# A change to a kernel

A Trainium2 kernel in Tile. Each change is traced through the code before it is run; then its result is given, and at the end why.

## The inputs

From the reference program:

~~~python
D_MODEL = 1024
BATCH = 1
SEQ = 128
DEPTH = 2
DEC_BATCH = 1
DEC_SEQ = 512
PAST_LEN = 128
GRID_W = 64
D_MIX = D_MODEL
W_SSM = D_MIX // 4
W_SWA = D_MIX // 4
W_AX = D_MIX // 4
W_FNET = D_MIX - W_SSM - W_SWA - W_AX
HEAD_DIM = 64
N_Q_HEADS = W_SWA // HEAD_DIM
N_KV_HEADS = 2
Q_PER_KV = N_Q_HEADS // N_KV_HEADS
KV_W = N_KV_HEADS * HEAD_DIM
SSM_GROUP = 16
N_SSM_GROUPS = W_SSM // SSM_GROUP
SSM_STATE = 64
WINDOW = 128
Q_BLOCK = 128
ROPE_BASE = 10000.0
D_FF = 2816
N_MOD = 9
EPS = 1e-6
P_IN = W_SSM + W_SWA + 2 * KV_W + W_AX + 2 * KV_W + W_FNET
kernel_name = "hybrid_diffusion_parallel_heads_step"
~~~

The reference program's inputs, by name, type and shape:

~~~text
x_prompt: float32 [1, 128, 1024]
x_sample: float32 [1, 512, 1024]
cache_swa_kv: float32 [1, 2, 2, 128, 2, 64]
cache_axial_kv: float32 [1, 2, 2, 128, 2, 64]
state_ssm: float32 [1, 2, 2, 16, 64, 2]
c: float32 [1, 1024]
c_ctx: float32 [1024]
w_mod: float32 [2, 1024, 9216]
b_mod: float32 [2, 9216]
norm_ffn1: float32 [2, 1024]
norm_mix: float32 [2, 1024]
norm_ffn2: float32 [2, 1024]
ffn1_w_gate: float32 [2, 1024, 2816]
ffn1_w_up: float32 [2, 1024, 2816]
ffn1_w_down: float32 [2, 2816, 1024]
ffn2_w_gate: float32 [2, 1024, 2816]
ffn2_w_up: float32 [2, 1024, 2816]
ffn2_w_down: float32 [2, 2816, 1024]
w_in: float32 [2, 1024, 1536]
w_out: float32 [2, 1024, 1024]
ssm_lambda_re: float32 [2, 2, 16, 64]
ssm_lambda_im: float32 [2, 2, 16, 64]
ssm_b_re: float32 [2, 2, 16, 64, 16]
ssm_b_im: float32 [2, 2, 16, 64, 16]
ssm_c_re: float32 [2, 2, 16, 16, 64]
ssm_c_im: float32 [2, 2, 16, 16, 64]
ssm_log_dt: float32 [2, 2, 16]
ssm_d: float32 [2, 256]
ssm_w_glu: float32 [2, 256, 256]
ssm_b_glu: float32 [2, 256]
swa_sink: float32 [2, 4]
ax_q_norm: float32 [2, 64]
ax_k_norm: float32 [2, 64]
fnet_w: float32 [2, 256, 256]
fnet_b: float32 [2, 256]
final_norm: float32 [1024]
~~~

## The kernel

This version passes the check below. Parts that the changes do not touch are left out, as marked.

~~~python
import math
from contextlib import ExitStack
from itertools import chain
import numpy as np
import concourse.bass as bass
import concourse.tile as tile
from concourse import mybir
F32 = mybir.dt.float32
F32R = mybir.dt.float32r
BF16 = mybir.dt.bfloat16
AF = mybir.ActivationFunctionType
OP = mybir.AluOpType
AX = mybir.AxisListType
P = 128
D = 1024
DB = 8
NCTX = 128
NLAT = 512
NTOK = 640
# ... lines 20 to 24 left out
RING = 6
RING_A = 2
HALVES = ((0, 256), (256, 384))
CHUNKS = ((0, 4), (4, 6), (10, 6), (16, 6))
CHUNKS4 = ((0, 4), (4, 4), (8, 2), (10, 4), (14, 4), (18, 4))
T_SUM = 2300
T_BC = 3900
LEAD = 2
# ... lines 33 to 38 stand in the diff
E_F32 = float(np.float32(math.e))
E_DELTA = math.e / E_F32 - 1.0
MAGIC = 12582912.0
def _consts():
# ... lines 43 to 58 left out
    cl, sl = dft(512, 258)
    c["k_dftl"] = np.stack([cl, sl]).reshape(2, 4, 128, 258).transpose(2, 0, 1, 3).copy()
# ... lines 61 to 64 left out
    c["k_dfth"] = ch.reshape(2, 2, 128, 256).transpose(2, 0, 1, 3).copy()
    inv = np.float32(10000.0) ** (-np.arange(16, dtype=np.float32) / np.float32(16))
    rows = np.repeat(np.arange(8), 64).astype(np.float32)
    cols = np.tile(np.arange(64), 8).astype(np.float32)
    a = np.concatenate([rows[:, None] * inv, cols[:, None] * inv], axis=-1).astype(np.float32)
# ... lines 70 to 74 left out
class Net:
    def __init__(self, tc, a, depth=DEPTH, dump=None):
# ... lines 77 to 83 left out
        self.wq = []
        self.raw = {}
        self.ready = {}
        self.i_use = 0
        self.i_prep = 0
        self.slabs = []
        self.i_load = 0
        self.slab_left = {}
        self.side = []
        self.job = None
# ... lines 94 to 99 stand in the diff
        self.m_use = 0
        self.mslab = {}
        self.mod_bufs = 4
# ... lines 103 to 108 left out
    def pool(self, name, bufs=1, **kw):
        return self.es.enter_context(self.tc.tile_pool(name=name, bufs=bufs, reuse_waits="tile", **kw))
    def b(self, shape, dt=F32, name="b"):
        return self.ps.tile(shape, dt, tag="b", bufs=4, name=name)
    def d2(self, name="d2"):
        return self.ps.tile([P, 2, 512], F32, tag="d", bufs=2, name=name)
    def t(self, n=384, name="t", dt=F32):
        return self.tmp.tile([P, n], dt, tag="t", bufs=5, name=name)
    def evac(self, out, in_):
        self.n_act ^= 1
        if self.n_act:
            self.nc.scalar.activation(out, in_, AF.Copy)
        else:
            self.nc.vector.tensor_copy(out, in_)
    def add_slab(self, src, pieces):
        sid = len(self.slabs)
        self.slabs.append(src)
        self.slab_left[sid] = len(pieces)
# ... lines 127 to 136 stand in the diff
            v = t[:, 0:n_el]
            if len(shape) == 3:
                v = v.rearrange("p (k n) -> p k n", k=shape[1])
# ... lines 140 to 146 stand in the diff
        while self.i_prep < min(n, len(self.wq), self.limit):
            sid, f = self.wq[self.i_prep]
# ... lines 149 to 155 stand in the diff
            lo = pool.tile([P, 1024], F32R, tag=f"l{sl}", name="wlo")
            hv = hi[:, 0:k * w].rearrange("p (k n) -> p k n", k=k)
            lv = lo[:, 0:k * w].rearrange("p (k n) -> p k n", k=k)
            self.nc.scalar.activation(hv, v, AF.Copy)
            self.nc.vector.tensor_tensor(lv, v, hv, op=OP.subtract)
            self.ready[self.i_prep] = (hv, lv)
            self.slab_left[sid] -= 1
            if self.slab_left[sid] == 0:
                self.raw.pop(sid)
            self.load_upto(sid + self.raw_bufs)
            self.i_prep += 1
    def w(self, ahead=2):
        i = self.i_use
        self.i_use += 1
        self.prep_to(i + 1 + ahead)
        return self.ready.pop(i)
    def later(self, ns, f):
        self.side.append([ns, f])
    def tick(self, ns):
# ... lines 175 to 180 left out
        if self.job is not None:
            self.job_ns -= ns
            if self.job_ns <= 0:
                self.job_ns = 2500
                if next(self.job, "end") == "end":
# ... lines 186 to 198 left out
    def mm3(self, out, pairs):
        n = len(pairs)
        for i, (wh, wl, xh, xl) in enumerate(pairs):
            self.nc.tensor.matmul(out, wh, xh, start=(i == 0), stop=False)
            self.nc.tensor.matmul(out, wh, xl, start=False, stop=False)
            self.nc.tensor.matmul(out, wl, xh, start=False, stop=(i == n - 1))
        w = out.shape[-1]
        self.tick(n * 3 * (w * 0.417 + 2.5))
    def setup(self):
# ... lines 208 to 211 left out
        self.rawp = self.pool("rawp", bufs=3)
        self.raw_bufs = 3
        self.ps = self.pool("ps", space=bass.MemoryType.PSUM)
# ... lines 215 to 230 left out
        V = self.t(P, "V")
# ... lines 232 to 234 left out
        def rows(key, src, n):
            nonlocal r
            nc.sync.dma_start(out=V[r:r + n, :], in_=src)
            self.vrow[key] = r
            r += n
# ... lines 240 to 249 left out
        pv = self.b([P, 4, P], name="pv")
# ... lines 251 to 257 left out
        self.cs = per.tile([P, DB, 32], F32, name="cs")
# ... lines 259 to 267 left out
        self.G = {}
# ... lines 269 to 301 left out
    def mod_to(self, n, ns=None):
# ... lines 303 to 308 left out
        while self.m_use < n:
            self.mod_step()
    def mod_fin(self, l, gi, ev):
# ... lines 312 to 315 left out
        src = pt.rearrange("p s (t m) -> p t s m", t=4)
        dst = self.modT[l][:, gi * 8:gi * 8 + 8, :].rearrange("p (t s) v -> p t s v", t=4)
        bias = self.bmod[:, l, gi * 8:gi * 8 + 8].rearrange("p (t s) -> p t s", t=4)
        for v in range(2):
            nc.vector.tensor_tensor(dst[:, :, :, v], src[:, :, :, v], bias, op=OP.add)
        self.mod_done(l, gi)
    def mod_done(self, l, gi):
        nc = self.nc
        m = self.modT[l]
        def make_a(j, nm):
            A = self.per.tile([P, DB, 2], F32, name=f"A{j}", tag=f"A{j}", bufs=2)
# ... lines 327 to 329 left out
            nc.vector.scalar_tensor_tensor(A, sc, 1.0, nv[:, :, None].to_broadcast([P, DB, 2]),
                                           op0=OP.add, op1=OP.mult)
            self.A[l, j] = A
        def make_g(j, f):
            G = self.per.tile([P, DB, 2], F32, name=f"G{j}", tag=f"G{j}", bufs=2)
            nc.vector.tensor_scalar(G, m[:, 8 * (3 * j + 2):8 * (3 * j + 3), :], f, None, op0=OP.mult)
            self.G[l, j] = G
# ... lines 337 to 341 left out
    def load_x(self):
        nc, a = self.nc, self.a
        self.rs_tok = self.per.tile([P, 5], F32, name="rs_in", tag="rst", bufs=2)
# ... lines 345 to 351 stand in the diff
            c0 = (i * P) - HALVES[half][0]
            for q in range(2):
                pt = self.b([P, 4, P], name="xT")
                for s in range(4):
                    nc.tensor.transpose(pt[:, s, :], xt[:, (4 * q + s) * P:(4 * q + s + 1) * P], self.ident)
                self.evac(self.hT[half][:, 4 * q:4 * q + 4, c0:c0 + P], pt)
        self.rstd_from(ss, 0, 5)
    def rstd_from(self, ss, c0, n):
        nc = self.nc
        ms = self.per.tile([P, 5], F32, name="ms", tag="ms", bufs=2)
        nc.vector.tensor_scalar(ms[:, 0:n], ss[:, c0:c0 + n], 1.0 / D, EPS, op0=OP.mult, op1=OP.add)
        nc.gpsimd.tensor_tensor(self.rs_tok[:, c0:c0 + n], ms[:, 0:n], self.mhalf.to_broadcast([P, n]), op=OP.pow)
    def norm_bc(self, half):
        nc = self.nc
        c0, w = HALVES[half]
        n = w // P
        dg = self.t(w, "diag")
        for i in range(n):
            nc.vector.tensor_scalar(dg[:, i * P:(i + 1) * P], self.ident, self.rs_tok[:, c0 // P + i:c0 // P + i + 1],
# ... lines 371 to 376 left out
    def x_tiles(self, half):
        w = HALVES[half][1]
        return (self.xp.tile([P, DB, w], F32R, name=f"xh{half}", tag=f"xh{half}"),
                self.xp.tile([P, DB, w], F32R, name=f"xl{half}", tag=f"xl{half}"))
    def x_prep(self, half, l, j, rb):
        nc = self.nc
        c0, w = HALVES[half]
        xh, xl = self.x_tiles(half)
        A = self.A[l, j]
        B = self.modT[l][:, 24 * j:24 * j + 8, :]
        parts = ((0, 128, 0), (128, 256, 1)) if half == 0 else ((0, 384, 1),)
        for k in range(DB):
# ... lines 389 to 411 left out
    def sq_sum(self, half):
        nc = self.nc
        c0, w = HALVES[half]
# ... lines 415 to 422 left out
    def residual(self, half, k, y, G):
        nc = self.nc
        parts = ((0, 128, 0), (128, 256, 1)) if half == 0 else ((0, 384, 1),)
        for s, e, v in parts:
            h = self.hT[half][:, k, s:e]
            nc.vector.scalar_tensor_tensor(h, y[:, s:e], G[:, k, v:v + 1], h, op0=OP.mult, op1=OP.add)
# ... lines 429 to 435 left out
    def ffn_specs(self, l, nm, chunks):
        a = self.a
        wg, wu, wd = a[f"{nm}_w_gate"][l], a[f"{nm}_w_up"][l], a[f"{nm}_w_down"][l]
        def slab(w, f0, n):
            src = w[:, f0 * P:(f0 + n) * P].rearrange("(k p) f -> p k f", p=P)
            return src, [P, DB, n * P]
        sl = {}
        for c0, n in chunks:
# ... lines 444 to 451 left out
            for dp in range(4):
                src = wd[c0 * P:(c0 + n) * P, dp * 256:(dp + 1) * 256].rearrange("(f p) d -> p f d", p=P)
                self.add_slab((src, [P, n, 256]), [(lambda v: v[:, :, 0:P]), (lambda v: v[:, :, P:2 * P])])
    def ffn(self, l, j, nxt, chunks):
        nc = self.nc
        hps = ExitStack()
        hp = hps.enter_context(self.tc.tile_pool(name="hp", bufs=1, reuse_waits="tile"))
        nf = max(n for _, n in chunks)
        for ci, (c0, n) in enumerate(chunks):
            hh = [hp.tile([P, nf, w], F32R, name=f"hh{i}", tag=f"hh{i}") for i, (_, w) in enumerate(HALVES)]
            hl = [hp.tile([P, nf, w], F32R, name=f"hl{i}", tag=f"hl{i}") for i, (_, w) in enumerate(HALVES)]
            def gate_up(f, half, wts):
                w = HALVES[half][1]
# ... lines 465 to 470 left out
                xh, xl = self.x[half]
                for o, (wh, wl) in ((g, wts[0]), (u, wts[1])):
                    self.mm3(o, [(wh[:, k, :], wl[:, k, :], xh[:, k, :], xl[:, k, :]) for k in range(DB)])
# ... lines 474 to 477 left out
                nc.scalar.activation(hh[half][:, f, :], hx[:, 0:w], AF.Copy)
                nc.vector.tensor_tensor(hl[half][:, f, :], hx[:, 0:w], hh[half][:, f, :], op=OP.subtract)
            lead = LEAD if ci == 0 else 1
            f = 0
            while f < n:
                grp = [f + i for i in range(lead if f == 0 else 1)]
                wts = {}
                for half in range(2):
                    for ff in grp:
                        if half == 0:
                            wts[ff] = [self.w(self.ahead), self.w(self.ahead)]
# ... lines 489 to 504 stand in the diff
    def open_modp(self, bufs):
        self.mod_bufs = bufs
        self.e_mod, self.modp = self.open_pool("modp")
    def ssm_tables(self, pro, l):
        nc, a = self.nc, self.a
        V, G, A = nc.vector, nc.gpsimd, nc.scalar
        N = NG
        R = 2 * NG
        lamn = self.t(P, "lamn")
        for ri, nm in enumerate(("ssm_lambda_re", "ssm_lambda_im")):
            nc.sync.dma_start(out=lamn[ri * NG:(ri + 1) * NG, 0:P].rearrange("g (d p) -> g d p", d=2),
                              in_=a[nm][l].rearrange("d g p -> g d p"))
        ldt = pro.tile([P, NG], F32, name="ldt")
        s = a["ssm_log_dt"]
        for d in range(2):
# ... lines 520 to 528 stand in the diff
        for ri, nm in enumerate(("ssm_c_re", "ssm_c_im")):
            for gh in range(2):
                nc.sync.dma_start(out=cnv[:, ri, gh, :].rearrange("q (d p) -> q d p", d=2),
# ... lines 532 to 541 left out
        yield
        pl = self.b([P, 512], name="pl")
        nc.tensor.transpose(pl[:, 0:R], lamn[0:R, 0:P], self.ident[0:R, 0:R])
# ... lines 545 to 551 stand in the diff
        A.activation(bT.rearrange("p c r -> p (c r)"), pb, AF.Copy)
        cT = pro.tile([P, 2, NG, 16], F32, name="cT")
        pc = self.b([P, 4, P], name="pc")
        for ri in range(2):
            for gh in range(2):
                nc.tensor.transpose(pc[:, 2 * ri + gh, :], cnv[:, ri, gh, :], self.ident)
        A.activation(cT.rearrange("p r g c -> p (r g c)"), pc.rearrange("p a b -> p (a b)"), AF.Copy)
        cnt = [0]
        def T():
            cnt[0] += 1
            return pro.tile([P, NG], F32, name=f"z{cnt[0]}")
# ... lines 563 to 572 left out
        def pow_e(x):
            G.tensor_tensor(zp, self.ecol.to_broadcast([P, N]), x, op=OP.pow)
# ... lines 575 to 578 left out
        yield
# ... lines 580 to 586 left out
        c1 = 1.5703125
# ... lines 588 to 599 left out
        cs = ts(T(), r2, 2.443315711809948e-05, -1.388731625493765e-03, OP.mult, OP.add)
# ... lines 601 to 618 left out
        cv = tt(m3, m3, m2, OP.add)
# ... lines 620 to 677 left out
        for ri in range(2):
# ... lines 679 to 705 left out
        for qd in range(4):
# ... lines 707 to 750 left out
            for t in range(4):
                src = zs[32 * t:32 * t + 16, 0:240]
                src = bass.AP(tensor=src.tensor, offset=src.offset + 112, ap=[list(src.ap[0]), [-16, 8], [1, P]])
# ... lines 754 to 761 left out
        for c0 in (256, 768):
# ... lines 763 to 765 left out
    def proj_tile(self, ti, ws, kper, n, evac, between=None):
        nc = self.nc
        half = 0 if ti < 2 else 1
        c0 = ti * P - HALVES[half][0]
        if self.x[half] is None:
            self.flush()
        xh, xl = self.x[half]
        ps = self.b([P, 512], name="pj")
# ... lines 774 to 782 left out
    def proj_u(self, l):
# ... lines 784 to 788 left out
        for half, (c0, w) in enumerate(HALVES):
            if self.x[half] is None:
                self.flush()
            xh, xl = self.x[half]
# ... lines 793 to 801 left out
            if half == 1:
# ... lines 803 to 805 left out
                self.U = self.pp.tile([P, NG, NCK], F32, name="U", tag="U")
# ... lines 807 to 809 left out
    def proj(self, c, ti, ws):
        def evac(ps):
            self.evac(self.Pt[c][:, ti, 0:256].rearrange("p (g k d) -> p k g d", g=2, k=2),
                      ps[:, 0:256].rearrange("p (k g d) -> p k g d", g=2, k=2))
            self.evac(self.Pt[c][:, ti, 256:512], ps[:, 256:512])
        self.proj_tile(ti, ws, 2, 512, evac)
    def ssm_init(self, l):
# ... lines 817 to 822 left out
        for ri in range(2):
            nc.tensor.transpose(pz[:, ri * NG:(ri + 1) * NG], snv[:, :, ri], self.ident[0:NG, 0:NG])
        ee = self.pp.tile([P, NSLOT, 2, NG], F32, name="ee", tag="ee")
        self.ee = ee
# ... lines 827 to 832 left out
    def ssm_e(self, l):
        nc = self.nc
        ee, U = self.ee, self.U
# ... lines 836 to 857 left out
    def ssm_scan(self, l):
        ee = self.ee
        w = self.wscan[l]
        eng = self.nc.gpsimd
        for s in range(1, 65):
            if s <= 16:
                x, pv, n = ee[:, s:s + 18:17], ee[:, s - 1:s + 17:17], 2
            else:
                x, pv, n = ee[:, 17 + s:18 + s], ee[:, 16 + s:17 + s], 1
# ... lines 867 to 873 left out
    def ssm_y(self, l, mx):
        nc, a = self.nc, self.a
        ee = self.ee
        wg = mx.tile([P, 2, 256], F32, name="wg", tag="wg")
# ... lines 878 to 883 left out
        sx = mx.tile([P, 2, NG, NCK], F32, name="Sx", tag="sx")
# ... lines 885 to 898 left out
        for ri in range(2):
# ... lines 900 to 941 left out
        yield
        yield
        r0 = self.vrow["b_glu"] + 2 * l
        hb = self.per.tile([P, 2], F32, name="hb", tag="hb", bufs=2)
        nc.vector.tensor_scalar(hb, self.vec[:, r0:r0 + 2], 0.5, None, op0=OP.mult)
        for m in range(2):
            for half, (c0, w) in enumerate(HALVES):
                pz = self.b([P, 512], name="pz")
                for blk in range(2):
                    nc.tensor.matmul(pz[:, 0:w], wg[:, blk, m * P:(m + 1) * P], gl[:, blk, c0:c0 + w],
# ... lines 952 to 954 left out
                t2 = self.t(w, "gy")
                nc.vector.tensor_scalar(t2[:, 0:w], gl[:, m, c0:c0 + w], 0.5, None, op0=OP.mult)
                nc.vector.scalar_tensor_tensor(t1[:, 0:w], t1[:, 0:w], 1.0, t2[:, 0:w], op0=OP.add, op1=OP.mult)
                self.split(t1[:, 0:w], m, c0, w)
                yield
    def merged_tiles(self):
        self.mg = [self.x_tiles(h) for h in range(2)]
    def split(self, src, blk, c0, w, bias=None):
        nc = self.nc
        for half, (h0, hw) in enumerate(HALVES):
            s, e = max(c0, h0), min(c0 + w, h0 + hw)
            if s >= e:
                continue
            hi = self.mg[half][0][:, blk, s - h0:e - h0]
            lo = self.mg[half][1][:, blk, s - h0:e - h0]
            v = src[:, s - c0:e - c0]
            if bias is None:
                nc.scalar.activation(hi, v, AF.Copy)
                nc.vector.tensor_tensor(lo, v, hi, op=OP.subtract)
# ... lines 974 to 994 stand in the diff
            for cb in range(2):
                ps = self.b([P, 512], name="f1")
                c = slice(cb * P, (cb + 1) * P)
                nc.tensor.matmul(ps[:, 0:66], u[:, 0, c], dc[:, cs, :], start=True, stop=True)
                for kb in range(4):
                    nc.tensor.matmul(ps[:, 66:FC], u[:, 1 + kb, c], dl[:, cs, kb, :], start=(kb == 0), stop=(kb == 3))
                self.evac(ab[:, cs, cb, :], ps[:, 0:FC])
                yield
        f = mx.tile([P, 2, NTOK], F32, name="ff", tag="ff")
        for mb in range(2):
            pq = []
            for cs in (1, 0):
                ps = self.b([P, 512], name="f2")
                for cb in range(2):
                    nc.tensor.matmul(ps[:, 0:FC], dh[:, cs, cb, mb * P:(mb + 1) * P], ab[:, cs, cb, :],
                                     start=(cb == 0), stop=(cb == 1))
                pq.append(ps)
            q = self.t(FC, "fq")
            nc.scalar.activation(q[:, 0:FC], pq[0][:, 0:FC], AF.Copy)
            p = pq[1]
            fm = f[:, mb]
            nc.vector.tensor_tensor(fm[:, 0:65], p[:, 0:65], q[:, 0:65], op=OP.subtract)
            nc.vector.tensor_tensor(fm[:, 65:128], p[:, 63:0:-1], q[:, 63:0:-1], op=OP.add)
            nc.vector.tensor_tensor(fm[:, 128:385], p[:, 66:323], q[:, 66:323], op=OP.subtract)
            nc.vector.tensor_tensor(fm[:, 385:640], p[:, 321:66:-1], q[:, 321:66:-1], op=OP.add)
            yield
        r0 = self.vrow["fnet_b"] + 2 * l
        for nb in range(2):
            for half, (c0, w) in enumerate(HALVES):
                ps = self.b([P, 512], name="f3")
                for mb in range(2):
                    nc.tensor.matmul(ps[:, 0:w], fw[:, mb, nb * P:(nb + 1) * P], f[:, mb, c0:c0 + w],
                                     start=(mb == 0), stop=(mb == 1))
                self.split(ps[:, 0:w], 6 + nb, c0, w, bias=self.vec[:, r0 + nb:r0 + nb + 1])
                yield
    def rope_tile(self, X, qr, ti):
# ... lines 1031 to 1049 left out
    def ax_norm(self, l):
        nc, a = self.nc, self.a
        gn = self.tmp.tile([P, 6, 64], F32, name="gn", tag="sq1", bufs=1)
        for h0, n, nm in ((0, 4, "ax_q_norm"), (4, 2, "ax_k_norm")):
            s = a[nm]
            nc.sync.dma_start(out=gn[:, h0:h0 + n, :],
                              in_=bass.AP(tensor=s.tensor, offset=s.offset + l * 64, ap=[[0, P], [0, n], [1, 64]]))
        ss = self.axss
        X = self.Pt[2]
        nc.vector.tensor_scalar(ss, ss, 1.0 / 64.0, EPS, op0=OP.mult, op1=OP.add)
        sv = ss.rearrange("p t h -> p (t h)")
        nc.gpsimd.tensor_tensor(sv, sv, self.mhalf.to_broadcast([P, 30]), op=OP.pow)
        yield
        yield
        for ti in range(5):
            x = X[:, ti, 0:384].rearrange("p (h d) -> p h d", d=64)
            nc.vector.tensor_tensor(x, x, ss[:, ti, :, None].to_broadcast([P, 6, 64]), op=OP.mult)
            nc.vector.tensor_tensor(x, x, gn, op=OP.mult)
            if ti == 0:
                self.kv_out(X, "new_axial_kv", l)
            else:
                self.rope_tile(X, self.qr[1], ti - 1)
            yield
# ... lines 1073 to 1078 left out
        v = self.pp.tile([P, P], F32, name="cv", tag=tag)
# ... lines 1080 to 1085 left out
    def qk_T(self, X, qr, ck, qt):
        nc = self.nc
        qv = X[:, :, 0:256].rearrange("p t (g x) -> p t g x", g=2)
        qw = qr.rearrange("p t (g x) -> p t g x", g=2)
        def put(i, srcs):
            pt = self.b([P, 4, P], name="qkT")
            for n, s in enumerate(srcs):
                nc.tensor.transpose(pt[:, n, :], s, self.ident)
            self.evac(qt[i].rearrange("p a b -> p (a b)"), pt.rearrange("p a b -> p (a b)"))
        put(0, [qw[:, t, 0] for t in range(4)])
        yield
        put(2, [X[:, 1 + t, 256:384] for t in range(4)])
        yield
        put(5, [qv[:, 0, 0], qv[:, 0, 1], X[:, 0, 256:384], ck])
        yield
        put(3, [qv[:, 1 + t, 0] for t in range(4)])
        yield
        put(1, [qw[:, t, 1] for t in range(4)])
        yield
        put(4, [qv[:, 1 + t, 1] for t in range(4)])
        yield
    def att_ctx(self, X, qt, blk0, mx, sink=None):
        nc = self.nc
        S = self.d2("Sc")[:, :, 0:256].rearrange("p k (g x) -> p k g x", g=2)
        for kv in range(2):
            pr = slice(kv * 64, kv * 64 + 64)
            for g in range(2):
                nc.tensor.matmul(S[:, kv, g, :], qt[5][pr, g, :], qt[5][pr, 2, :], start=True, stop=True)
        st = mx.tile([P, 4, 4], F32, name="stc", tag="stc", bufs=2)
        m, nb, su, es = (st[:, i, :] for i in range(4))
        nc.vector.tensor_reduce(m.rearrange("p (k g) -> p k g", k=2), S, axis=AX.X, op=OP.max)
        if sink is not None:
            nc.vector.tensor_tensor(m, m, sink[1], op=OP.max)
        nc.vector.tensor_scalar(nb, m, -0.125, None, op0=OP.mult)
        ex = self.t(512, "exc")
        for h in range(4):
            nc.scalar.activation(ex[:, h * P:(h + 1) * P], S[:, h // 2, h % 2, :], AF.Exp, bias=nb[:, h:h + 1],
                                 scale=0.125, accum_out=su[:, h:h + 1])
        if sink is not None:
            nc.vector.tensor_tensor(es, sink[0], nb, op=OP.add)
            nc.scalar.activation(es, es, AF.Exp)
        yield
        if sink is not None:
            nc.vector.tensor_tensor(su, su, es, op=OP.add)
        nc.vector.reciprocal(su, su)
        exv = ex.rearrange("p (h k) -> p h k", h=4)
        nc.vector.tensor_tensor(exv, exv, su[:, :, None].to_broadcast([P, 4, P]), op=OP.mult)
        yield
        T = self.b([P, 4, P], name="Tc")
        for h in range(4):
            nc.tensor.transpose(T[:, h, :], exv[:, h, :], self.ident)
        pc = self.t(512, "ptc")
        self.evac(pc, T.rearrange("p a b -> p (a b)"))
        yield
        O = self.b([P, 2, P], name="Oc")
        for kv in range(2):
            for g in range(2):
                h = 2 * kv + g
                nc.tensor.matmul(O[64 * g:64 * g + 64, kv, :], X[:, 0, 384 + kv * 64:448 + kv * 64],
                                 pc[:, h * P:(h + 1) * P], start=True, stop=True, skip_group_check=True)
        for kv in range(2):
            self.split(O[:, kv, :], blk0 + kv, 0, P)
# ... lines 1148 to 1158 stand in the diff
                k0, k1 = max(qb - 1, 0), min(qb + 1, 3)
                n = k1 - k0 + 1
                masks = [(0, 0)] if qb > 0 else []
                if qb < 3:
                    masks.append((n - 1, 1))
                nc.tensor.matmul(S[:, 0:n * P], qt[g][pr, qb, :],
                                 qt[2][pr, k0:k1 + 1, :].rearrange("p a b -> p (a b)"),
                                 start=True, stop=False, skip_group_check=True)
                for i, (sl, w) in enumerate(masks):
                    nc.tensor.matmul(S[:, sl * P:(sl + 1) * P], self.identb, self.mask[:, w, :],
                                     start=False, stop=(i == len(masks) - 1), skip_group_check=True)
            else:
                k0, n = 0, 4
                nc.tensor.matmul(S[:, 0:512], qt[g][pr, qb, :],
                                 qt[2][pr].rearrange("p a b -> p (a b)"), start=True, stop=True)
            nc.tensor.matmul(S[:, n * P:(n + 1) * P], qt[3 + g][pr, qb, :], qt[5][pr, 3, :],
                             start=True, stop=True, skip_group_check=True)
            W = (n + 1) * P
            st = mx.tile([P, 4], F32, name="st", tag="st", bufs=6)
            m, nb, su, es = (st[:, i:i + 1] for i in range(4))
            nc.vector.tensor_reduce(m, S[:, 0:W], axis=AX.X, op=OP.max)
            h = 2 * kv + g
            if sink is not None:
                nc.vector.tensor_scalar(nb, m, sink[1][:, h:h + 1], -0.125, op0=OP.max, op1=OP.mult)
            else:
                nc.vector.tensor_scalar(nb, m, -0.125, None, op0=OP.mult)
            ex = exs()
            nc.scalar.activation(ex[:, 0:W], S[:, 0:W], AF.Exp, bias=nb, scale=0.125, accum_out=su)
            if sink is not None:
                nc.scalar.activation(es, sink[0][:, h:h + 1], AF.Exp, bias=nb)
            state[u] = (S, ex, su, es, k0, n)
        def mid(u):
            S, ex, su, es, k0, n = state[u]
            if sink is not None:
                nc.vector.tensor_tensor(su, su, es, op=OP.add)
            nc.vector.reciprocal(su, su)
# ... lines 1195 to 1229 stand in the diff
            yield "two" if i >= 1 else "one"
# ... lines 1231 to 1237 stand in the diff
            if i < len(units):
                mid(units[i])
# ... lines 1240 to 1254 stand in the diff
        first = DB if nxt is None else 4
        if nxt is not None:
            self.sq_start()
        db = 0
        while db < first:
            k = lead if db == 0 else 1
            wds = [self.w(self.ahead) for _ in range(k)]
            for half in range(2):
                for i in range(k):
                    one(db + i, half, wds[i])
            db += k
        if nxt is None:
            return
        wds = [self.w(0) for _ in range(4)]
        for db in range(4):
            one(4 + db, 0, wds[db])
            self.prep_to(self.i_use + min(db, 2))
        self.x = [None, None]
        self.finish_half(0, nxt[0], nxt[1])
        for db in range(4):
            one(4 + db, 1, wds[db])
        self.finish_half(1, nxt[0], nxt[1])
    def sinks(self, l):
        nc = self.nc
        sk = self.pp.tile([P, 2, 4], F32, name="sink", tag="sink", bufs=1)
# ... lines 1280 to 1283 left out
    def mixer(self, l):
        nc = self.nc
        e_pp, self.pp = self.open_pool("pp", side="right")
        pp = self.pp
        self.Pt = [pp.tile([P, 5, 256 if c == 0 else 512], F32, name=f"P{c}", tag=f"P{c}") for c in range(3)]
        self.proj_u(l)
        sink = self.sinks(l)
        cvs, cks = self.cache_v("cache_swa_kv", l, "cv0"), self.cache_k("cache_swa_kv", l, "ck0")
        cva, cka = self.cache_v("cache_axial_kv", l, "cv1"), self.cache_k("cache_axial_kv", l, "ck1")
        ws = [self.w(0) for _ in range(4)]
        for ti in range(5):
            self.proj(1, ti, ws)
            self.prep_to(self.i_use + min(ti, 2))
            if ti == 0:
                self.ssm_init(l)
# ... lines 1299 to 1307 stand in the diff
            if ti < 4:
                self.rope_tile(self.Pt[1], self.qr[0], ti)
# ... lines 1310 to 1371 stand in the diff
            for g in list(live):
                if next(g, "end") == "end":
                    live.remove(g)
    def output(self):
# ... lines 1376 to 1378 left out
        for half in range(2):
            for k in range(DB):
                h = self.hT[half][:, k, :]
                if k % 2:
                    nc.vector.tensor_scalar(h, h, self.vec[:, r0 + k:r0 + k + 1], None, op0=OP.mult)
                else:
                    nc.scalar.activation(h, h, AF.Copy, scale=self.vec[:, r0 + k:r0 + k + 1])
# ... lines 1386 to 1392 stand in the diff
                    nc.tensor.transpose(pt[:, s, :], self.hT[half][:, 4 * q + s, c0:c0 + P], self.ident)
                dst = o[:, q * 512:(q + 1) * 512]
                if q:
# ... lines 1396 to 1401 left out
def build(tc, a, depth=DEPTH):
    n = Net(tc, a, depth)
    nc = n.nc
    with tc.manual_schedule():
        n.setup()
        dr = n.pool("dr", space=bass.MemoryType.DRAM)
        n.tabe = [dr.tile([P, NG, 256], F32, name=f"tabe{l}") for l in range(depth)]
        n.tabm = [dr.tile([P, NG, 384], F32, name=f"tabm{l}") for l in range(depth)]
        n.ud = [dr.tile([P, NG, NCK], F32, name=f"ud{l}") for l in range(depth)]
# ... lines 1411 to 1421 stand in the diff
        n.load_x()
        for _ in range(16):
            n.mod_step()
        rb = [n.norm_bc(h) for h in range(2)]
        n.flush()
        n.prep_to(2)
# ... lines 1428 to 1430 left out
        for l in range(depth):
            last = l + 1 == depth
            for j in (0, 2):
                tab = 0 if l == 0 and j == 0 else (l + 1 if j == 2 and not last else None)
                chunks = CHUNKS if tab is None else CHUNKS4
                n.open_modp(2)
                if tab is not None:
                    e_pro, pro = n.open_pool("pro")
                    n.job = n.ssm_tables(pro, tab)
# ... lines 1440 to 1444 left out
                n.ffn(l, j, (l, 1) if j == 0 else ((None, None) if last else (l + 1, 0)), chunks)
                n.mod_to(n.m_limit)
                n.run_job()
                if tab is not None:
# ... lines 1449 to 1478 left out
~~~

## The check

Each version is built for the chip and then run in the instruction-level simulator with its race detector on. The run must end, and the outputs must be finite and agree with the reference within bounds. A version can fail by a data race, a semaphore race, a deadlock, NaN or inf, wrong values, a read of memory that it has not written, or a refusal by the build. The simulator fills memory that was never written with NaN and refuses most reads of bytes that still belong to an earlier tile. Tile gives a tile its slot at its first write; tiles of one tag take their slots in the order in which the code first writes them, while other ready work may be reordered; a deadlock over slots is found when the kernel is built. The race detector takes semaphore waits and drains, with what follows from them, as order. Queue order serves between TensorE's matmuls and transposes, except in the row-tile case below; on another engine it does not order a compute instruction's write after an earlier compute instruction's read, whatever the distance. It also counts as data races, when nothing orders them, two engines on one PSUM bank and 32-partition quadrant, reads included; two matmuls from different row tiles of one tiling mode into one bank and quadrant; and two Pool instructions in which different Q7 cores both read or both write the same 16 partitions, the cores being counted from each operand's start partition. A wait on an engine's compute instruction covers its earlier compute instructions. Most reads of SBUF or PSUM bytes last written under another tensor's name are refused, padding included.

## Change 1, to the kernel above

~~~diff
--- before.py
+++ after.py
@@ -33,6 +33,9 @@
 NG = 16
 NCK = 80
 FC = 324
+RAW = 2064
+OUT1 = (6, 7, 0, 1, 2, 3)
+OUT2 = (4, 5)
 SLOT_CTX = 0
 SLOT_LAT = 17
 NSLOT = 82
@@ -94,6 +97,7 @@
         self.job_ns = 0
         self.chunks = CHUNKS
         self.limit = 0
+        self.load_limit = 0
         self.seg = []
         self.mseq = [(l, gi, k) for l in range(depth) for gi in range(9) for k in range(DB)]
         self.m_load = 0
@@ -127,10 +131,10 @@
         for f in pieces:
             self.wq.append((sid, f))
     def load_upto(self, n):
-        while self.i_load < min(n, len(self.slabs)):
+        while self.i_load < min(n, len(self.slabs), self.load_limit):
             s = self.i_load
             srcs, shape = self.slabs[s]
-            t = self.rawp.tile([P, 2048], F32, tag="raw", name="raw")
+            t = self.rawp.tile([P, RAW], F32, tag="raw", name="raw")
             n_el = 1
             for x in shape[1:]:
                 n_el *= x
@@ -140,7 +144,7 @@
             if not isinstance(srcs, list):
                 srcs = [(srcs, slice(None))]
             for src, sl in srcs:
-                self.nc.sync.dma_start(out=v[:, :, sl], in_=src)
+                self.nc.sync.dma_start(out=v[:, sl], in_=src)
             self.raw[s] = v
             self.i_load += 1
     def prep_to(self, n):
@@ -149,7 +153,7 @@
             self.load_upto(sid + 1)
             v = f(self.raw[sid])
             k, w = v.shape[1], v.shape[2]
-            sl = self.i_ring % RING
+            sl = self.i_ring % self.ring_n
             self.i_ring += 1
             pool = self.ring_a if sl < RING_A else self.ring_b
             hi = pool.tile([P, 1024], F32R, tag=f"h{sl}", name="whi")
@@ -345,7 +349,7 @@
         ss = self.per.tile([P, 5], F32, name="ss_in", tag="ss", bufs=2)
         for i in range(5):
             src = a["x_prompt"][0] if i == 0 else a["x_sample"][0, (i - 1) * P:i * P, :]
-            xt = self.rawp.tile([P, 2048], F32, tag="raw", name="xin")
+            xt = self.rawp.tile([P, RAW], F32, tag="raw", name="xin")
             nc.sync.dma_start(out=xt[:, 0:D], in_=src)
             nc.scalar.activation(xt[:, D:2 * D], xt[:, 0:D], AF.Square, accum_out=ss[:, i:i + 1])
             half = 0 if i < 2 else 1
@@ -489,16 +493,17 @@
                         gate_up(ff, half, wts[ff])
                 f += len(grp)
             last = ci == len(chunks) - 1
-            self.res_phase(n, [(hh[i], hl[i]) for i in range(2)], range(n), (l, j), nxt if last else None)
+            self.res_phase(n, [(hh[i], hl[i]) for i in range(2)], [(f, f) for f in range(n)], (l, j), nxt if last else None)
         hps.close()
     def open_pool(self, name, **kw):
         e = ExitStack()
         return e, e.enter_context(self.tc.tile_pool(name=name, bufs=1, reuse_waits="tile", **kw))
     def open_ring_a(self):
         self.e_ra, self.ring_a = self.open_pool("ra")
-        self.i_ring = 0
+        self.i_ring, self.ring_n = 0, RING_A
     def open_ring_b(self):
         self.e_rb, self.ring_b = self.open_pool("rb")
+        self.i_ring, self.ring_n = RING_A, RING
     def close_ring(self):
         self.e_rb.close()
         self.e_ra.close()
@@ -520,9 +525,9 @@
             nc.sync.dma_start(out=ldt[64 * d:64 * d + 64],
                               in_=bass.AP(tensor=s.tensor, offset=s.offset + l * 2 * NG + d * NG,
                                           ap=[[0, 64], [1, NG]]))
-        bn = self.rawp.tile([P, 2048], F32, tag="raw", name="bn")
+        bn = self.rawp.tile([P, RAW], F32, tag="raw", name="bn")
         for ri, nm in enumerate(("ssm_b_re", "ssm_b_im")):
-            nc.sync.dma_start(out=bn[ri * NG:(ri + 1) * NG, :].rearrange("g (d x) -> g d x", d=2),
+            nc.sync.dma_start(out=bn[ri * NG:(ri + 1) * NG, 0:2048].rearrange("g (d x) -> g d x", d=2),
                               in_=a[nm][l].rearrange("d g p c -> g d (p c)"))
         cn = self.t(512, "cn")
         cnv = cn.rearrange("p (r h x) -> p r h x", r=2, h=2)
@@ -545,7 +550,7 @@
         lam = pro.tile([P, 2, NG], F32, name="lamT")
         V.tensor_copy(lam.rearrange("p r g -> p (r g)"), pl[:, 0:R])
         pb = self.b([P, 512], name="pb")
-        bnv = bn[0:R, :].rearrange("q (x c) -> q x c", c=16)
+        bnv = bn[0:R, 0:2048].rearrange("q (x c) -> q x c", c=16)
         for c in range(16):
             nc.tensor.transpose(pb[:, c * R:(c + 1) * R], bnv[:, :, c], self.ident[0:R, 0:R])
         bT = pro.tile([P, 16, R], F32, name="bT", tag="rt")
@@ -974,21 +979,21 @@
             else:
                 nc.scalar.activation(hi, v, AF.Identity, bias=bias)
                 nc.vector.scalar_tensor_tensor(lo, v, bias, hi, op0=OP.add, op1=OP.subtract)
-    def fnet_load(self, l, mx):
+    def fnet_load(self, l):
         nc, a = self.nc, self.a
-        big = mx.tile([P, 3088], F32, name="fc", tag="fc")
-        sm = mx.tile([P, 660], F32, name="fs", tag="fs")
-        self.f_dl = big[:, 0:2064].rearrange("p (s k n) -> p s k n", s=2, k=4)
-        self.f_dh = big[:, 2064:3088].rearrange("p (s k n) -> p s k n", s=2, k=2)
+        dl = self.rawp.tile([P, RAW], F32, tag="raw", name="dl")
+        sm = self.pp.tile([P, 644], F32, name="fs", tag="fs")
+        self.f_dl = dl.rearrange("p (s k n) -> p s k n", s=2, k=4)
         self.f_dc = sm[:, 0:132].rearrange("p (s n) -> p s n", s=2)
         self.f_w = sm[:, 132:644].rearrange("p (k n) -> p k n", k=2)
         nc.sync.dma_start(out=self.f_dl, in_=a["k_dftl"])
         nc.sync.dma_start(out=self.f_dc, in_=a["k_dftc"])
-        nc.sync.dma_start(out=self.f_dh, in_=a["k_dfth"])
         nc.sync.dma_start(out=self.f_w, in_=a["fnet_w"][l].rearrange("(k p) n -> p k n", p=P))
     def fnet(self, l, mx):
         nc, a = self.nc, self.a
-        dl, dh, dc, fw = self.f_dl, self.f_dh, self.f_dc, self.f_w
+        dl, dc, fw = self.f_dl, self.f_dc, self.f_w
+        dh = mx.tile([P, 2, 2, 256], F32, name="fd", tag="fd")
+        nc.sync.dma_start(out=dh, in_=a["k_dfth"])
         ab = mx.tile([P, 2, 2, FC], F32, name="ab", tag="ab")
         u = self.Pt[0]
         for cs in range(2):
@@ -1148,11 +1153,10 @@
         yield
     def att(self, X, qt, blk0, mx, cv, PT, exs, sink=None, band=False):
         nc = self.nc
-        units = [(kv, qh, ql, g) for kv in range(2) for qh in range(2) for ql in range(2) for g in range(2)]
+        units = [(kv, qb, g) for kv in range(2) for qb in range(4) for g in range(2)]
         state = {}
         def front(u):
-            kv, qh, ql, g = u
-            qb = 2 * qh + ql
+            kv, qb, g = u
             pr = slice(kv * 64, kv * 64 + 64)
             S = self.b([P, 512], name="Sb") if band else self.d2("S").rearrange("p a b -> p (a b)")
             if band:
@@ -1195,35 +1199,26 @@
             W = (n + 1) * P
             nc.vector.tensor_scalar(ex[:, 0:W], ex[:, 0:W], su, None, op0=OP.mult)
         def back(u):
-            kv, qh, ql, g = u
+            kv, qb, g = u
             S, ex, su, es, k0, n = state.pop(u)
             for i in range(n + 1):
                 nc.tensor.transpose(S[:, i * P:(i + 1) * P], ex[:, i * P:(i + 1) * P], self.ident)
             Sv = S[:, 0:(n + 1) * P].rearrange("p (a b) -> p a b", b=P)
-            cs = slice(ql * P, ql * P + P)
             if band:
-                self.evac(PT[g][:, k0:k0 + n, cs], Sv[:, 0:n])
-                self.evac(PT[g][:, 4, cs], Sv[:, n])
+                self.evac(PT[:, g, k0:k0 + n], Sv[:, 0:n])
+                self.evac(PT[:, g, 4], Sv[:, n])
             else:
-                self.evac(PT[g][:, 0:5, cs], Sv)
-        def pv(kv, qh):
+                self.evac(PT[:, g], Sv)
+        def pv(kv, qb):
             O = self.b([P, 512], name="O")
             vs = slice(384 + kv * 64, 448 + kv * 64)
-            seq = [(cv[:, kv * 64:kv * 64 + 64], 4, 0, 256)]
-            for kb in range(4):
-                if band:
-                    q = [ql for ql in range(2) if abs(2 * qh + ql - kb) <= 1]
-                    if not q:
-                        continue
-                    c0, c1 = q[0] * P, (q[-1] + 1) * P
-                else:
-                    c0, c1 = 0, 256
-                seq.append((X[:, 1 + kb, vs], kb, c0, c1))
-            for i, (v, kb, c0, c1) in enumerate(seq):
+            seq = [(cv[:, kv * 64:kv * 64 + 64], 4)]
+            seq += [(X[:, 1 + kb, vs], kb) for kb in range(4) if not band or abs(qb - kb) <= 1]
+            for i, (v, kb) in enumerate(seq):
                 for g in range(2):
-                    nc.tensor.matmul(O[64 * g:64 * g + 64, c0:c1], v, PT[g][:, kb, c0:c1],
+                    nc.tensor.matmul(O[64 * g:64 * g + 64, 0:P], v, PT[:, g, kb, :],
                                      start=(i == 0), stop=(i == len(seq) - 1), skip_group_check=True)
-            self.split(O[:, 0:256], blk0 + kv, P + qh * 256, 256)
+            self.split(O[:, 0:P], blk0 + kv, P + qb * P, P)
         for i in range(len(units) + 1):
             if i < len(units):
                 front(units[i])
@@ -1231,7 +1226,7 @@
             if i >= 1:
                 u = units[i - 1]
                 back(u)
-                if u[2:] == (1, 1):
+                if u[2] == 1:
                     yield "one"
                     pv(u[0], u[1])
             yield "one"
@@ -1240,15 +1235,37 @@
             yield "one"
     def out_specs(self, l):
         w = self.a["w_out"][l]
-        for dp in range(4):
-            src = w[:, dp * 256:(dp + 1) * 256].rearrange("(f p) d -> p f d", p=P)
-            self.add_slab((src, [P, 8, 256]), [(lambda v: v[:, :, 0:P]), (lambda v: v[:, :, P:2 * P])])
+        def rows(blocks, c0, n):
+            srcs, k = [], 0
+            while k < len(blocks):
+                e = k + 1
+                while e < len(blocks) and blocks[e] == blocks[e - 1] + 1:
+                    e += 1
+                src = w[blocks[k] * P:(blocks[e - 1] + 1) * P, c0:c0 + n].rearrange("(f p) d -> p f d", p=P)
+                srcs.append((src, slice(k, e)))
+                k = e
+            return srcs
+        for blocks in (OUT1, OUT2):
+            for dp in range(4):
+                self.add_slab((rows(blocks, dp * 256, 256), [P, len(blocks), 256]),
+                              [(lambda v: v[:, :, 0:P]), (lambda v: v[:, :, P:2 * P])])
+    def out1(self, l):
+        for db in range(DB):
+            wd = self.w(1)
+            for half in range(2):
+                w = HALVES[half][1]
+                y = self.b([P, 512], name="y1")
+                xh, xl = self.mg[half]
+                self.mm3(y[:, 0:w], [(wd[0][:, i, :], wd[1][:, i, :], xh[:, f, :], xl[:, f, :])
+                                     for i, f in enumerate(OUT1)])
+                self.residual(half, db, y, self.G[l, 1])
+                yield
     def res_phase(self, n, xs, order, G, nxt, lead=1):
         def one(db, half, wd):
             w = HALVES[half][1]
             y = self.b([P, 512], name="y")
             xh, xl = xs[half]
-            self.mm3(y[:, 0:w], [(wd[0][:, f, :], wd[1][:, f, :], xh[:, f, :], xl[:, f, :]) for f in order])
+            self.mm3(y[:, 0:w], [(wd[0][:, f, :], wd[1][:, f, :], xh[:, g, :], xl[:, g, :]) for f, g in order])
             self.residual(half, db, y, self.G[G])
             if nxt is not None:
                 self.sq_add(half, db)
@@ -1299,9 +1316,10 @@
                 self.ssm_e(l)
                 self.ssm_scan(l)
         self.kv_out(self.Pt[1], "new_swa_kv", l)
-        qrt = self.rawp.tile([P, 2048], F32, tag="raw", name="qr").rearrange("p (s t x) -> p s t x", s=2, t=4)
+        qrt = self.rawp.tile([P, RAW], F32, tag="raw", name="qr")[:, 0:2048].rearrange("p (s t x) -> p s t x", s=2, t=4)
         self.qr = [qrt[:, 0], qrt[:, 1]]
         ws = [self.w(0) for _ in range(4)]
+        self.fnet_load(l)
         for ti in range(5):
             self.proj(2, ti, ws)
             self.ax_sq(ti)
@@ -1310,62 +1328,58 @@
         self.close_ring()
         self.merged_tiles()
         e_mx, mx = self.open_pool("mx", side="right")
-        self.fnet_load(l, mx)
-        gens = [self.ssm_y(l, mx), self.fnet(l, mx), self.ax_norm(l)]
-        self.weave(gens)
-        fcq = mx.tile([P, 6, 4, P], F32, name="fcq", tag="fc")
-        qs = [fcq[:, i] for i in range(6)]
-        p0 = pp.tile([P, 2, 4, P], F32, name="qa0", tag="P0")
-        qa = [p0[:, 0], p0[:, 1]] + [pp.tile([P, 4, P], F32, name="qa2", tag="tab", bufs=2) for _ in range(2)]
-        qa.append(mx.tile([P, 4, P], F32, name="qa4", tag="fs"))
-        qa.append(mx.tile([P, 4, P], F32, name="qa5", tag="wg"))
-        pts = pp.tile([P, 2, 5, 256], F32, name="pts", tag="ee")
-        pta = mx.tile([P, 2, 5, 256], F32, name="pta", tag="sx")
-        pool_ex = [pp.tile([P, 2, NTOK], F32, name="ex0", tag="U"), mx.tile([P, 2, 648], F32, name="ex1", tag="ab"),
-                   mx.tile([P, 2, NTOK], F32, name="ex2", tag="ff")]
-        cnt = [0, 0]
-        def ex_s():
-            cnt[0] += 1
-            i = cnt[0] % 3
-            return pool_ex[i // 2][:, i % 2]
-        def ex_a():
-            cnt[1] += 1
-            i = 3 + cnt[1] % 3
-            return pool_ex[i // 2][:, i % 2]
         self.open_ring_a()
-        self.limit = self.seg[l + 1]
+        self.limit, self.load_limit = self.seg[l + 1]
+        self.weave([self.fnet(l, mx), self.ax_norm(l)])
+        fd = mx.tile([P, 2, 4, P], F32, name="qs0", tag="fd")
+        fq = mx.tile([P, 2, 4, P], F32, name="qs1", tag="fq")
+        p0 = pp.tile([P, 2, 4, P], F32, name="qs2", tag="P0")
+        qs = [t[:, i] for t in (p0, fd, fq) for i in range(2)]
         for _ in self.qk_T(self.Pt[1], self.qr[0], cks, qs):
             pass
-        ga = self.att(self.Pt[1], qs, 2, mx, cvs, [pts[:, 0], pts[:, 1]], ex_s, sink, True)
-        gt = self.qk_T(self.Pt[2], self.qr[1], cka, qa)
-        for _ in gt:
-            next(ga, None)
-        gb = self.att(self.Pt[2], qa, 4, mx, cva, [pta[:, 0], pta[:, 1]], ex_a)
-        gc = chain(self.att_ctx(self.Pt[1], qs, 2, mx, sink), self.att_ctx(self.Pt[2], qa, 4, mx))
-        step, wait = 0, 0
-        live = {0: ga, 1: gb}
-        while live:
-            calm = True
-            for i in list(live):
-                r = next(live[i], "end")
-                if r == "end":
-                    del live[i]
-                calm = calm and r != "two"
+        pts = mx.tile([P, 2, 5, P], F32, name="pts", tag="ff")
+        exs = mx.tile([P, 2, 648], F32, name="exs", tag="ab")
+        ga = self.att(self.Pt[1], qs, 2, mx, cvs, pts, self.ring2(exs), sink, True)
+        gc = self.att_ctx(self.Pt[1], qs, 2, mx, sink)
+        gy = self.ssm_y(l, mx)
+        step = 0
+        for r in ga:
             step += 1
-            wait += 1
-            if calm and wait >= 4:
-                wait = 0
+            if step % 3 == 1:
+                next(gy, None)
+            if step > 40 and step % 3 == 0:
                 next(gc, None)
-            if step == 30:
-                self.prep_to(self.i_use + 1)
-            if step == 40:
-                self.prep_to(self.i_use + 2)
-        for _ in gc:
+        for _ in chain(gc, gy):
+            pass
+        sx = mx.tile([P, 5, 4, P], F32, name="qa0", tag="sx")
+        wg = mx.tile([P, 4, P], F32, name="qa1", tag="wg")
+        qa = [sx[:, i] for i in range(5)] + [wg]
+        pta = pp.tile([P, 2, 5, P], F32, name="pta", tag="ee")
+        exa = pp.tile([P, 2, NTOK], F32, name="exa", tag="U")
+        go = self.out1(l)
+        for _ in self.qk_T(self.Pt[2], self.qr[1], cka, qa):
+            pass
+        gb = self.att(self.Pt[2], qa, 4, mx, cva, pta, self.ring2(exa))
+        gd = self.att_ctx(self.Pt[2], qa, 4, mx)
+        step = 0
+        for r in gb:
+            step += 1
+            if step % 3 == 1:
+                next(go, None)
+            if step > 8 and step % 6 == 0:
+                next(gd, None)
+        for _ in chain(gd, go):
             pass
         e_mx.close()
         e_pp.close()
         self.open_ring_b()
-        self.res_phase(8, self.mg, (0, 1, 2, 3, 6, 7, 4, 5), (l, 1), (l, 2), lead=2)
+        self.res_phase(len(OUT2), self.mg, list(enumerate(OUT2)), (l, 1), (l, 2), lead=2)
+    def ring2(self, t):
+        state = [0]
+        def f():
+            state[0] ^= 1
+            return t[:, state[0]]
+        return f
     def weave(self, gens):
         live = list(gens)
         while live:
@@ -1386,7 +1400,7 @@
         for i in range(5):
             half = 0 if i < 2 else 1
             c0 = (i * P) - HALVES[half][0]
-            o = self.rawp.tile([P, 2048], F32, tag="raw", name="yo")
+            o = self.rawp.tile([P, RAW], F32, tag="raw", name="yo")
             for q in range(2):
                 pt = self.b([P, 4, P], name="yT")
                 for s in range(4):
@@ -1411,11 +1425,11 @@
         for l in range(depth):
             n.ffn_specs(l, "ffn1", CHUNKS4 if l == 0 else CHUNKS)
             n.proj_specs(l)
-            n.seg.append(len(n.wq))
+            n.seg.append((len(n.wq), len(n.slabs)))
             n.out_specs(l)
             n.ffn_specs(l, "ffn2", CHUNKS4 if l + 1 < depth else CHUNKS)
-        n.seg.append(1 << 30)
-        n.limit = n.seg[0]
+        n.seg.append((1 << 30, 1 << 30))
+        n.limit, n.load_limit = n.seg[0]
         n.open_ring_a()
         n.open_ring_b()
         n.open_modp(8)
~~~

### Trace

1. Hunks in order.
- Constants `RAW = 2064`, `OUT1`, `OUT2`; a `load_limit` counter.
- `load_upto`: load cap, raw tile of 2064 columns, destination `v[:, sl]` instead of `v[:, :, sl]`.
- `prep_to`: ring modulus `self.ring_n`; `open_ring_a` sets (0, 2), `open_ring_b` sets (2, 6).
- `load_x`, `ssm_tables`, `output`: raw tile width, with explicit `0:2048` views.
- `ffn`: order passed as pairs.
- `fnet_load`/`fnet`: `dl` in tag `raw`, `fs` in `pp`, `dh` in `mx` tag `fd`.
- `att`: units per single query block, one `PT` tile, 128-column `O`.
- `out_specs`, `out1`, `res_phase`: the output projection split into blocks 6,7,0,1,2,3 and then 4,5.
- `mixer`: SWA woven with `ssm_y`, axial attention woven with `out1`; tags fd, P0, ff, ab, sx, wg, ee, U reused.
- `build`: `seg` holds (pieces, slabs).

2. Does `v[:, sl]` address the right rows? `rows(OUT1, c0, 256)`: k=0 gives e=2, rows 768:1024, slice(0,2); k=2 gives e=6, rows 0:512, slice(2,6). The view is [P,6,256], 1536 elements, below 2064. Sources are [128,2,256] and [128,4,256], equal to their destinations. OUT2 gives rows 512:768, slice(0,2), view [P,2,256]. Non-list sources get `slice(None)`, the whole view either way. A list user with column slices would break, but `proj_specs` and part of `ffn_specs` are left out. The printed `slab` helper returns a single source, and printed projection widths are contiguous (512 for swa, 512 for axial). No printed line shows a column list; this stays as a residual risk.

3. Piece order. OUT1 gives 4 slabs × 2 pieces = 8, one per `db` in `out1`; each is [P,6,128] = 768 ≤ 1024. OUT2 gives 8 more, [P,2,128]. `enumerate(OUT2)` gives (0,4),(1,5): weight row 0 with merged block 4, row 1 with block 5. In `ffn` the pairs are (f,f), as before.

4. Ring slots. In `out1`, `w(1)` at piece 0 prepares 0 and 1 in slots 0 and 1. At piece 1 it prepares 2 in slot 0, after both halves of piece 0 have issued their matmuls. At piece 7 it prepares 8 in slot 0. `open_ring_b` then sets the counter to 2, so 9,10,11,12 take slots 2,3,4,5 and 13 takes slot 0. Can 13 need the slot of held piece 8? `lead=2` holds 8 and 9 and prepares up to 9+ahead. A clash needs ahead ≥ 4. The value is left out, but `ffn` with LEAD=2 holds four pieces plus ahead in six slots using the same attribute, which fits only for ahead ≤ 2. With 2, pieces 8..11 occupy 0,2,3,4. Later, 12..15 occupy 5,0,1,2 and 16,17 occupy 3,4. No clash.

5. Raw slots, three. Can `dl` and `qrt` starve loads? `load_limit` stops loads after the projection slabs. The four `self.w(0)` before `fnet_load` finish converting the last two slabs, so `dl` finds a slot; `qrt` takes another at the first `rope_tile`. The next load is in `out1`, first advanced inside `gb`. By then `fnet` (all `dl` reads) and both `qk_T` runs (all `qr` reads) are already issued. All three slots can be released by earlier code. Closed by `for _ in self.qk_T(self.Pt[2], ...)` standing before `for r in gb`.

6. FNet tables. `k_dftl` is (128,2,4,258); 2·4·258 = 2064 fills `dl`. `k_dfth` is (128,2,2,256), equal to `dh`. `fs` has 132+512 = 644 elements. Each DMA writes the region that is later read.

7. Reused tags, in elements. fd 1024/1024; fq 1024, only user; P0 1280, new 1024; ff 1280/1280; ab 1296/1296; sx 2560/2560; wg 512/512; ee 2624, new 1280; U 1280/1280. The fnet readers of P0, fd, ff and ab are complete before their new writers. sx, wg, ee and U are rewritten after `chain(gc, gy)` drains `ssm_y`. One point: P0 is now rewritten before `ssm_y` begins. Printed `fnet` reads `Pt[0]` while the SSM uses `self.U` and `ee`; the middle of `ssm_y` is left out. All six q/k views are written by `put(0..5)` before attention reads them.

8. Attention buffers. `ring2` alternates two rows: front(1) writes the other row, and back(0) precedes front(2), which takes front(0)'s row again. Axial W = 640 fits a 640 row, band W ≤ 512 fits 648. `PT`: both g of one query block are written, then `pv` reads them, then the next back writes; Tile tracks that write-after-read. Band qb=0: written kb 0,1,4, read 4,0,1. qb=2: written 1,2,3,4, read the same. qb=3: 2,3,4. No unwritten PT column is read. `O` starts one group on partitions 0-63 and one on 64-127, disjoint quadrants, so each start clears only its own bits, as the Trainium skill's PSUM page describes. The columns `P + qb*P` cover 128..640.

9. PSUM slots. The old loop kept `att_ctx` away from yields marked "two"; the new one ignores the mark. Axial yields: i=0 gives steps 1,2,3; i=1 gives 4,5,6 with "two" at 4; i=2 gives 7..10 with "two" at 7. After that the period is 7, "two" at residues 4 and 0. Tag d has two slots and both are held at "two". `gd` first advances at step 12 (12 mod 7 = 5), with only S(3) held, so `Sc` gets the other slot. Its readers are issued before its first yield. Step 18 is "two", but that stage of `gd` only normalises and allocates no d tile. So no slot cycle arises there.

10. In the band phase S comes from tag b, four slots, at most two held, and `gc` takes its d tile at step 42. Its T at step 48 and O at 51 fall on residues 6 and 2, one S held. `ssm_y` advances at steps 1,4,7,..., some of them "two", leaving two b slots. Printed parts of it use one `pz` at a time; the others are left out. In the axial phase `y1` is allocated and consumed within one step.

11. Dependencies of `out1`: blocks 6,7 come from fnet, 0,1 from `ssm_y`, 2,3 from `ga` and `gc`, all drained first. Blocks 4,5 come from `gb` and `gd`, both drained before `res_phase`. The 59 steps of `gb` advance `go` 20 times, enough for 16 yields. `residual` adds twice into `hT`; only the second pass calls `sq_add`, so the squares see the final value. `G[l, 1]` was needed in this mixer before too, and no printed mixer line builds it.

12. mx changes by about −12352−2640+4096+4096 = −6800 B, pp by about +2576, rawp by +192: lower in the mixer stage. In the projection stage pp and rawp add about 2768 B beside 32 KiB of ring b. The old mixer stage instead held mx with fc, sx, ff, ab, fs and wg, at least 37584 B, more than 32768+2768. The old peak is not exceeded.

13. Weighing: the riskiest new access is the `dl`/`qrt` share of tag raw beside slab loads, closed by `load_limit` and by both `qk_T` runs preceding `out1`. The context `Sc` tile is closed by step 12 not being a "two" step. Unseen list users of `v[:, sl]` and unseen b tiles of `ssm_y` remain. No printed line leads to a failure, so the forecast is a pass.

Verdict before the run: it passes the check (chance of passing: 73 in 100).

### Result

The version passed the check.

## Why change 1 passed

A near version deadlocked:

~~~text
DeadlockException: Deadlock detected!
Tile qr_6599 (needed by I-6651, InstTensorTensor from kernel.py::1044) is waiting for a slot of tag 'raw' of pool 'rawp' (bufs=3); all of that tag's slots are held by dl_6611, raw_6509, raw_6604.
Tile f1_6806 (needed by I-6807, InstMatmult from kernel.py::1002) is waiting for a slot of tag 'b' of pool 'ps' (bufs=4); all of that tag's slots are held by pj_6653, pj_6689, pj_6725, pj_6761.
If the tiles on a line above must be live at the same time, raise bufs= for their tag or give some of them another tag.
  line 1488, in kernel: with tile.TileContext(nc) as tc:
~~~

From that version to this one:

~~~diff
--- before.py
+++ after.py
@@ -98,4 +98,5 @@
         self.chunks = CHUNKS
         self.limit = 0
+        self.load_limit = 0
         self.seg = []
         self.mseq = [(l, gi, k) for l in range(depth) for gi in range(9) for k in range(DB)]
@@ -131,5 +132,5 @@
             self.wq.append((sid, f))
     def load_upto(self, n):
-        while self.i_load < min(n, len(self.slabs)):
+        while self.i_load < min(n, len(self.slabs), self.load_limit):
             s = self.i_load
             srcs, shape = self.slabs[s]
@@ -1329,5 +1330,5 @@
         e_mx, mx = self.open_pool("mx", side="right")
         self.open_ring_a()
-        self.limit = self.seg[l + 1]
+        self.limit, self.load_limit = self.seg[l + 1]
         self.weave([self.fnet(l, mx), self.ax_norm(l)])
         fd = mx.tile([P, 2, 4, P], F32, name="qs0", tag="fd")
@@ -1425,9 +1426,9 @@
             n.ffn_specs(l, "ffn1", CHUNKS4 if l == 0 else CHUNKS)
             n.proj_specs(l)
-            n.seg.append(len(n.wq))
+            n.seg.append((len(n.wq), len(n.slabs)))
             n.out_specs(l)
             n.ffn_specs(l, "ffn2", CHUNKS4 if l + 1 < depth else CHUNKS)
-        n.seg.append(1 << 30)
-        n.limit = n.seg[0]
+        n.seg.append((1 << 30, 1 << 30))
+        n.limit, n.load_limit = n.seg[0]
         n.open_ring_a()
         n.open_ring_b()
~~~

The easiest break was tag `raw`, three slots. `prep_to` follows each piece with `self.load_upto(sid + self.raw_bufs)`, so converting the last two projection slabs would also load the next two, the first output slabs. `limit` then forbids converting them, so they keep their slots. The kernel before the change survived: two such slabs plus `qr` made three. Change 1 adds `dl`, which `fnet_load` writes before the first `rope_tile` writes `qr`, making four.

The near version shows this. `qr_6599` waits while `dl_6611`, `raw_6509` and `raw_6604` hold the slots. `dl` is released only after `fnet`, whose `f1_6806` waits for a `b` slot held by four `pj` tiles. Likely their evacuations or later consumers sit behind the blocked rope work; the message does not name that link.

`while self.i_load < min(n, len(self.slabs), self.load_limit):` stops loading at the slab count stored in `seg`. `self.limit, self.load_limit = self.seg[l + 1]` raises both caps together, after projection. The next loads come from `out1`, when the last uses of `dl` and `qr` are already issued. The deciding rule, that a tile keeps its slot until its last use and a cycle of slot waits is found at build, comes from the message and the stated slot behaviour. No program existed in the near version.

On a chip. No chip run of this version is shown, and a pass in the simulator leaves that open.

The trace in hindsight. The forecast was right. Step 5 decided it: it ties `load_limit` to the shared `raw` tag and to both `qk_T` runs issued before `out1`. It asks about loads being starved, whereas the failing run had early loads starving `qr`, and it does not count the four tiles that would compete without the cap. Recounted: 59 steps of `gb`, 20 advances of `go` for 16 yields, and -12352 - 2640 + 4096 + 4096 = -6800 B. Step 2 (list sources), step 4 (`ahead`), step 5 (pieces per projection slab) and step 10 (the rest of `ssm_y`) rested on left-out lines; the pass settles that none of them breaks this version.

To carry over. When a new long-lived tile joins a tag that a prefetcher also fills, count its slots at every first write in the tag while that tile is live, including slabs loaded ahead that a separate limit forbids consuming, and check that the load cap and the use cap move together.
